# A change to a kernel

A Trainium2 kernel in Tile. Each change is traced through the code before it is run; then its result is given, and at the end why.

## The reference

~~~python
import jax, jax.numpy as jnp
from jax import lax
import numpy as np
D_MODEL = 2048
BATCH = 1
SEQ = 512
DEPTH = 1
HEAD_DIM = 64
A_HEADS = 8
A_WIDTH = A_HEADS * HEAD_DIM
DILATED_PAIRS = ((128, 1), (512, 4), (2048, 16))
B_WIDTH = 512
CONV_WIDTH = 31
C_Q_HEADS = 16
C_KV_HEADS = 2
C_WIDTH = C_Q_HEADS * HEAD_DIM
C_WINDOW = 128
MIX_WIDTH = A_WIDTH + B_WIDTH + C_WIDTH
IN_WIDTHS = (A_WIDTH, A_WIDTH, A_WIDTH,
             B_WIDTH, B_WIDTH,
             C_WIDTH, C_KV_HEADS * HEAD_DIM, C_KV_HEADS * HEAD_DIM)
IN_WIDTH = sum(IN_WIDTHS)
D_FF = -(-(8 * D_MODEL) // (3 * 256)) * 256
BLOCK = 128
EPS = 1e-6
kernel_name = "hybrid_dilated_conformer_swa_sink_block"
def _rms_norm(x, g):
    xf = x.astype(jnp.float32)
    y = xf * lax.rsqrt(jnp.mean(xf * xf, axis=-1, keepdims=True) + EPS)
    return (y * g.astype(jnp.float32)).astype(x.dtype)
def _layer_norm(x, g, b):
    xf = x.astype(jnp.float32)
    mu = jnp.mean(xf, axis=-1, keepdims=True)
    var = jnp.mean(jnp.square(xf - mu), axis=-1, keepdims=True)
    y = (xf - mu) * lax.rsqrt(var + EPS)
    return (y * g.astype(jnp.float32) + b.astype(jnp.float32)).astype(x.dtype)
def _band_attention(q, k, v, max_dist, sinks=None):
    N, L, Hq, hd = q.shape
    Hk = k.shape[2]
    G = Hq // Hk
    blk = min(BLOCK, L)
    nb = -(-L // blk)
    Lp = nb * blk
    C = blk + max_dist
    qb = jnp.pad(q, ((0, 0), (0, Lp - L), (0, 0), (0, 0))).reshape(N, nb, blk, Hk, G, hd)
    kp = jnp.pad(k, ((0, 0), (max_dist, Lp - L), (0, 0), (0, 0)))
    vp = jnp.pad(v, ((0, 0), (max_dist, Lp - L), (0, 0), (0, 0)))
    idx = jnp.arange(nb)[:, None] * blk + jnp.arange(C)[None, :]
    kb = kp[:, idx]
    vb = vp[:, idx]
    s = jnp.einsum('nbqhgd,nbkhd->nbhgqk', qb, kb,
                   preferred_element_type=jnp.float32) * (hd ** -0.5)
    qpos = jnp.arange(nb)[:, None] * blk + jnp.arange(blk)[None, :]
    kpos = idx - max_dist
    dist = qpos[:, :, None] - kpos[:, None, :]
    valid = (dist >= 0) & (dist <= max_dist) & (kpos[:, None, :] >= 0)
    s = jnp.where(valid[None, :, None, None], s, -jnp.inf)
    m = jnp.max(s, axis=-1)
    if sinks is not None:
        sk = sinks.astype(jnp.float32).reshape(Hk, G)[None, None, :, :, None]
        m = jnp.maximum(m, sk)
    p = jnp.exp(s - m[..., None])
    denom = jnp.sum(p, axis=-1)
    if sinks is not None:
        denom = denom + jnp.exp(sk - m)
    o = jnp.einsum('nbhgqk,nbkhd->nbqhgd', p, vb.astype(jnp.float32))
    denom_t = jnp.transpose(denom, (0, 1, 4, 2, 3))
    o = o / denom_t[..., None]
    lse = jnp.transpose(m, (0, 1, 4, 2, 3)) + jnp.log(denom_t)
    o = o.reshape(N, Lp, Hq, hd)[:, :L]
    lse = lse.reshape(N, Lp, Hq)[:, :L]
    return o, lse
def _dilated_mixture(q, k, v):
    B, S, H, hd = q.shape
    outs, lses = [], []
    for (w, d) in DILATED_PAIRS:
        def to_res(t):
            return t.reshape(B, S // d, d, H, hd).transpose(0, 2, 1, 3, 4).reshape(B * d, S // d, H, hd)
        o, lse = _band_attention(to_res(q), to_res(k), to_res(v), w // d)
        outs.append(o.reshape(B, d, S // d, H, hd).transpose(0, 2, 1, 3, 4).reshape(B, S, H, hd))
        lses.append(lse.reshape(B, d, S // d, H).transpose(0, 2, 1, 3).reshape(B, S, H))
    wts = jax.nn.softmax(jnp.stack(lses, axis=0), axis=0)
    return jnp.einsum('cbsh,cbshd->bshd', wts, jnp.stack(outs, axis=0))
def _conformer_conv(u, gate, conv_w, conv_b, ln_g, ln_b):
    h = u * jax.nn.sigmoid(gate)
    C = h.shape[-1]
    y = lax.conv_general_dilated(h, conv_w[:, None, :].astype(h.dtype), window_strides=(1,),
                                 padding=[(CONV_WIDTH - 1, 0)],
                                 dimension_numbers=('NWC', 'WIO', 'NWC'),
                                 feature_group_count=C)
    y = y + conv_b
    return jax.nn.silu(_layer_norm(y, ln_g, ln_b))
def setup_inputs(seed: int = 0) -> dict:
    key = jax.random.key(seed)
    ks = jax.random.split(key, 17)
    f32 = jnp.float32
    nrm = lambda k, shp: jax.random.normal(k, shp, dtype=f32)
    return {
        "x": nrm(ks[0], (BATCH, SEQ, D_MODEL)),
        "norm1_g": 1.0 + 0.02 * nrm(ks[1], (DEPTH, D_MODEL)),
        "w_in": nrm(ks[2], (DEPTH, D_MODEL, IN_WIDTH)) * D_MODEL ** -0.5,
        "a_q_g": 1.0 + 0.02 * nrm(ks[3], (DEPTH, HEAD_DIM)),
        "a_k_g": 1.0 + 0.02 * nrm(ks[4], (DEPTH, HEAD_DIM)),
        "conv_w": nrm(ks[5], (DEPTH, CONV_WIDTH, B_WIDTH)) * CONV_WIDTH ** -0.5,
        "conv_b": 0.02 * nrm(ks[6], (DEPTH, B_WIDTH)),
        "conv_ln_g": 1.0 + 0.02 * nrm(ks[7], (DEPTH, B_WIDTH)),
        "conv_ln_b": 0.02 * nrm(ks[8], (DEPTH, B_WIDTH)),
        "c_q_g": 1.0 + 0.02 * nrm(ks[9], (DEPTH, HEAD_DIM)),
        "c_k_g": 1.0 + 0.02 * nrm(ks[10], (DEPTH, HEAD_DIM)),
        "c_sinks": 0.5 * nrm(ks[11], (DEPTH, C_Q_HEADS)),
        "w_out": nrm(ks[12], (DEPTH, MIX_WIDTH, D_MODEL)) * MIX_WIDTH ** -0.5,
        "norm2_g": 1.0 + 0.02 * nrm(ks[13], (DEPTH, D_MODEL)),
        "w_gate": nrm(ks[14], (DEPTH, D_MODEL, D_FF)) * D_MODEL ** -0.5,
        "w_up": nrm(ks[15], (DEPTH, D_MODEL, D_FF)) * D_MODEL ** -0.5,
        "w_down": nrm(ks[16], (DEPTH, D_FF, D_MODEL)) * D_FF ** -0.5,
    }
def reference(x, norm1_g, w_in, a_q_g, a_k_g, conv_w, conv_b, conv_ln_g, conv_ln_b,
              c_q_g, c_k_g, c_sinks, w_out, norm2_g, w_gate, w_up, w_down):
    B, S, _ = x.shape
    splits = [int(s) for s in np.cumsum(IN_WIDTHS)[:-1]]
    for l in range(DEPTH):
        h = _rms_norm(x, norm1_g[l])
        proj = h @ w_in[l]
        aq, ak, av, bu, bg, cq, ck, cv = jnp.split(proj, splits, axis=-1)
        aq = _rms_norm(aq.reshape(B, S, A_HEADS, HEAD_DIM), a_q_g[l])
        ak = _rms_norm(ak.reshape(B, S, A_HEADS, HEAD_DIM), a_k_g[l])
        av = av.reshape(B, S, A_HEADS, HEAD_DIM)
        out_a = _dilated_mixture(aq, ak, av).reshape(B, S, A_WIDTH)
        out_b = _conformer_conv(bu, bg, conv_w[l], conv_b[l], conv_ln_g[l], conv_ln_b[l])
        cq = _rms_norm(cq.reshape(B, S, C_Q_HEADS, HEAD_DIM), c_q_g[l])
        ck = _rms_norm(ck.reshape(B, S, C_KV_HEADS, HEAD_DIM), c_k_g[l])
        cv = cv.reshape(B, S, C_KV_HEADS, HEAD_DIM)
        out_c, _ = _band_attention(cq, ck, cv, C_WINDOW - 1, sinks=c_sinks[l])
        out_c = out_c.reshape(B, S, C_WIDTH)
        mix = jnp.concatenate([out_a.astype(x.dtype), out_b.astype(x.dtype),
                               out_c.astype(x.dtype)], axis=-1)
        x = x + mix @ w_out[l]
        h2 = _rms_norm(x, norm2_g[l])
        x = x + (jax.nn.silu(h2 @ w_gate[l]) * (h2 @ w_up[l])) @ w_down[l]
    return x
_drawn_inputs = setup_inputs
def setup_inputs(seed=0):
    import zlib
    import numpy as np
    out = dict(_drawn_inputs(seed))
    spreads = {}
    factors = {'norm1_g': 6.191,
     'a_q_g': 8.0,
     'a_k_g': 8.0,
     'conv_b': 17.287,
     'conv_ln_g': 35.366,
     'conv_ln_b': 36.42,
     'c_q_g': 8.0,
     'c_k_g': 8.0,
     'c_sinks': 200.0,
     'norm2_g': 12.438}
    for name, (base, spread) in spreads.items():
        noise = np.random.default_rng([zlib.crc32(name.encode()), seed]).standard_normal(out[name].shape)
        drawn = base * np.exp(spread * noise) if base else spread * noise
        out[name] = __import__('jax').numpy.asarray(drawn.astype(out[name].dtype))
    for name, factor in factors.items():
        out[name] = (out[name] * factor).astype(out[name].dtype)
    return out
~~~

## The kernel

This version passes the check below. Parts that the changes do not touch are left out, as marked.

~~~python
from collections import defaultdict
from contextlib import ExitStack
import concourse.bass as bass
import concourse.tile as tile
from concourse import mybir
from concourse._compat import with_exitstack
from concourse.masks import make_identity
F32 = mybir.dt.float32
F32R = mybir.dt.float32r
I32 = mybir.dt.int32
AF = mybir.ActivationFunctionType
ALU = mybir.AluOpType
P = 128
T = 512
NT = T // P
D = 2048
KT = D // P
HD = 64
HALF = (slice(0, HD), slice(HD, 2 * HD))
EPS = 1e-6
BIG = -1.0e30
NF = 44
F_CHUNKS = [44]
N_IN = 30
HEAD4 = 4
TAPS = 31
NB = 4
OUT_ORDER = (list(range(16)), [n + o for n in range(6) for o in (0, 8)] + [6, 7, 14, 15])
TAP_TICKS = 1.72
SQ, VD, TD, EV = 3, 4, 2, 1
C_TICKS = (1, 6, 2, 2, 2, 2, 5, 1, 3)
A_TICKS = (0, 8, 2, 1, 3, 1, 3, 1, 2)
PROJ = ("bu0 bg0 bu1 bg1 cv ck cq0 bu2 cq3 cq1 cq5 bu3 cq2 bg2 cq7 "
        "bg3 ak2 cq4 ak0 av0 cq6 aq0 ak1 av1 aq1 av2 aq2 ak3 av3 aq3").split()
ROWS = "c0 c1 c2 c4 c5 c3 c7 c6 a0 a1 b2 b1 b0 b3 a2 a3".split()
N_SLOTS = 75
RAW_PLAIN = "22b sb 21 22a 11 sa 12".split()
RAW_BUFS = 7
RAW_EARLY = 5
SPLIT_BUFS = 3
X_AHEAD = 8
SPLIT_AHEAD = 2
ORDER = (5, 1, 7, 6, 2, 4, 3)
TH = T // 2
NJ = KT // 2
NP = NF // 2
GU_ORDER = [*range(1, 6), *range(7, NP), 0, 6]
STAY = (0, 6)
_A = [0, 0, 1, 2, 3, 4, 5, 6]
_B = [_A[n] + (6 if n == 0 else 7) for n in range(8)]
_C = [b + 8 for b in _B]
DOWN = [(n, *w) for ab in (zip(_A, _B), zip(_B, _C), zip(_C, [a + NP for a in _A])) for n, w in enumerate(ab)]
LAID = (5, 7, 6, 4, 3, 1, 2)
C_G1, C_G2, C_CW, C_CB, C_LG, C_LB, C_QK, C_SINK, C_ALL = 0, 16, 32, 156, 160, 164, 168, 172, 188
class Ticks:
    def __init__(self):
        self.now = 0
        self.due = defaultdict(list)
    def after(self, n, fn, *args):
        self.due[self.now + n].append((fn, args))
    def tick(self):
        for fn, args in self.due.pop(self.now, []):
            fn(*args)
        self.now += 1
    def drain(self):
        while self.due:
            self.tick()
class Heads(dict):
    def __init__(self, shared):
        super().__init__()
        self.shared = shared
    def __missing__(self, key):
        return self.shared[key]
@with_exitstack
def kernel_body(ctx: ExitStack, tc: tile.TileContext, xT, wi, wo, wgu, wd, cst_in, outT):
    nc = tc.nc
    cp = ctx.enter_context(tc.tile_pool(name="consts", bufs=1))
    wp = ctx.enter_context(tc.tile_pool(name="weights", bufs=1))
    sp = ctx.enter_context(tc.tile_pool(name="slots", bufs=N_SLOTS))
    ctx.enter_context(tc.manual_schedule())
    psum = {}
    def open_banks(**pools):
        if psum:
            psum.pop("stack").close()
        psum["stack"] = ctx.enter_context(ExitStack())
        for name, bufs in pools.items():
            psum[name] = psum["stack"].enter_context(
                tc.tile_pool(name=f"{name}{len(pools)}", bufs=bufs, space=bass.MemoryType.PSUM))
    open_banks(banks=8)
    ticks = Ticks()
    def slot(name, dt=F32, cols=T):
        return sp.tile([P, cols], dt, name=name, tag="s")
    def bank(name, cols=T):
        return psum["banks"].tile([P, cols], F32, name=name, tag="b")
# ... lines 95 to 99 left out
    def take(buf, key, n=1024):
        assert buf not in held
        held[buf] = key
        raws[key] = (wp.tile([P, 1024], F32, name=f"w{key}", tag=f"raw{buf}", bufs=1), n)
        return raws[key][0]
    def drop(key):
        for buf in [b for b, k in held.items() if k == key]:
            held.pop(buf)
        return raws.pop(key)
# ... lines 109 to 111 left out
    def group(name, m, n, blocks):
        key = {k: (k, name) for k in ("11", "12", "21", "22", "s")}
        for k in ("21", "22", "11", "12"):
            entries.append((k + "ab"[m] if k == "22" else k, key[k], blocks[k]))
        u = len(works)
        def add(to, a, b, last=None):
            def go():
                if to == a:
                    out = raws[key[to]][0]
                else:
                    out = take("s" + "ab"[m], key[to], n)
                nc.gpsimd.tensor_add(out[:, :n], raws[key[a]][0][:, :n], raws[key[b]][0][:, :n])
                if last:
                    drop(key[last])
            return go
# ... lines 127 to 136 left out
    def down_block(n, half, first, end):
        parts = [(first, min(end, NP)), (0, end - NP)] if first < NP else [(first - NP, end - NP)]
        return [bass.AP(tensor=wd.tensor, offset=wd.offset + (n * P * NF + half * NP + a) * P,
                        ap=[[NF * P, P], [1, (b - a) * P]]) for a, b in parts if b > a]
    for t, (n, first, end) in enumerate(DOWN):
        group(f"d{t}", t % 2, (end - first) * P, {f"{i + 1}{k + 1}": down_block(n + 8 * i, k, first, end)
                                                  for i in range(2) for k in range(2)})
    splits = {}
    at = {"entry": 0, "split": 0, "use": 0}
    def pump(limit):
        while at["entry"] < len(entries) and len(raws) < limit and entries[at["entry"]][0] not in held:
            buf, key, parts = entries[at["entry"]]
            t, o = take(buf, key, sum(p.shape[-1] for p in parts)), 0
            for part in parts:
                nc.sync.dma_start(t[:, o:o + part.shape[-1]], part)
                o += part.shape[-1]
            at["entry"] += 1
    def split_up_to(i):
        while at["split"] <= min(i, len(works) - 1):
# ... lines 156 to 158 left out
            hi = wp.tile([P, 1024], F32R, name=f"wh{u}", tag="hi", bufs=SPLIT_BUFS)
            lo = wp.tile([P, 1024], F32R, name=f"wl{u}", tag="lo", bufs=SPLIT_BUFS)
            if eng or "high" not in psum:
                eng = eng or nc.vector
                nc.scalar.copy(hi[:, :n], t[:, :n])
                eng.tensor_sub(lo[:, :n], t[:, :n], hi[:, :n].bitcast(F32))
            else:
                near = psum["high"].tile([P, 1024], F32R, name=f"wn{u}", tag="h")
# ... lines 167 to 171 left out
    def sums_now():
        for fn in sums.pop(at["use"], ()):
            fn()
    def next_unit():
        sums_now()
        u = at["use"]
        at["use"] += 1
        split_up_to(u + SPLIT_AHEAD)
        pump(RAW_EARLY if u < 20 else RAW_BUFS)
        return splits.pop(u)
    def mm3(out, wh, wl, xh, xl, start, stop):
        nc.tensor.matmul(out, wh, xh, start=start, stop=False)
        nc.tensor.matmul(out, wh, xl, start=False, stop=False)
        nc.tensor.matmul(out, wl, xh, start=False, stop=stop)
    cst = cp.tile([P, C_ALL], F32, name="cst")
    nc.scalar.dma_start(cst, cst_in)
    xs = []
    def load_first(k):
        x = slot(f"x{k}")
        nc.sync.dma_start(x, xT[k])
        xs.append(x)
    for k in range(X_AHEAD):
        load_first(k)
        u = k if k < 2 else k // 2 + 1
        if u < RAW_EARLY and (k < 2 or k % 2 == 0):
            pump(u + 1)
    nhalf = cp.tile([P, 8], F32, name="nhalf")
    nc.vector.memset(nhalf, -0.5)
    early = cp.tile([P, 1], F32, name="early")
    nc.scalar.activation(early, nhalf[:, :1], AF.Square)
    ident = cp.tile([P, P], F32, name="ident")
    make_identity(nc, ident)
    ones = cp.tile([P, 1], F32, name="ones")
    nc.vector.memset(ones, 1.0)
    bones = cp.tile([P, 2], F32, name="bones")
# ... lines 207 to 209 left out
    def col(i):
        return cst[:, i:i + 1]
    def stat_rows(out, src, rhs):
        for i in range(NT):
            nc.tensor.matmul(out[:, i], src[:, i * P:(i + 1) * P], rhs, start=True, stop=True)
    def spread(src4, name, b=None):
        b = bank(name) if b is None else b
        for i in range(NT):
            nc.tensor.transpose(b[:, i * P:(i + 1) * P], src4[:, i:i + 1].to_broadcast([P, P]), ident)
        return b
    def small(name, cols=NT):
        return cp.tile([P, cols], F32, name=name, tag="small", bufs=24)
# ... lines 222 to 224 left out
    gqk = cp.tile([P, 2], F32, name="gqk")
    nsink = cp.tile([P, 16], F32, name="nsink")
# ... lines 227 to 251 left out
    def scaled(x, g, tag, k):
        hi, lo = slot(f"{tag}h{k}", F32R), slot(f"{tag}l{k}", F32R)
        nc.scalar.activation(hi, x, AF.Copy, scale=g)
        nc.vector.scalar_tensor_tensor(lo, x, g, hi.bitcast(F32), op0=ALU.mult, op1=ALU.subtract)
        return hi, lo
    def add_square(acc, x, k, tag, eng=nc.gpsimd):
        if k == 0:
            nc.scalar.activation(acc, x, AF.Square)
        else:
            sq = slot(f"{tag}{k}")
            nc.scalar.activation(sq, x, AF.Square)
            eng.tensor_add(acc, acc, sq)
    def token_scale(acc, n, name, b=None):
        b = bank(name, NT) if b is None else b
        stat_rows(b[:, :, None], acc, ones)
        v, r = small(name + "v"), small(name + "r")
        nc.vector.tensor_scalar(v, b, 1.0 / n, EPS, op0=ALU.mult, op1=ALU.add)
        nc.gpsimd.tensor_tensor(r, v, nhalf[:, :NT], op=ALU.pow)
        return v, r
# ... lines 271 to 277 left out
    for k in range(KT):
        if k < 2 or k % 2 == 0:
            wh, wl = next_unit()
            o = 0
# ... lines 282 to 294 left out
    c64 = cp.tile([P, NT], F32, name="c64")
# ... lines 296 to 299 left out
    def project(name):
        b = bank(name)
        for half in range(2):
            wh, wl = next_unit()
            for kk in range(8):
                k = 8 * half + kk
                s = slice(kk * P, (kk + 1) * P)
                mm3(b, wh[:, s], wl[:, s], h_hi[k], h_lo[k], k == 0, k == KT - 1)
                if kk % 2 == 1:
                    ticks.tick()
        return b
    def spread_r1():
        b = spread(r1, "r1s")
        nc.scalar.copy(r1b, b)
    hconv, yconv = {}, {}
    def glu(j, bu, bg):
        t = slot(f"bg{j}")
        nc.vector.tensor_mul(t, bg, r1b)
        nc.scalar.activation(t, t, AF.Sigmoid)
        u = slot(f"bu{j}")
        nc.vector.tensor_mul(u, bu, r1b)
        nc.gpsimd.tensor_mul(u, u, t)
        hconv[j] = u
    def tap(j, i):
        w = TAPS - 1 - i
        c = col(C_CW + j * TAPS + w)
        if i == 0:
            yconv[j] = slot(f"y{j}")
            nc.vector.tensor_scalar(yconv[j], hconv[j], c, col(C_CB + j), op0=ALU.mult, op1=ALU.add)
        else:
            nc.vector.scalar_tensor_tensor(yconv[j][:, i:], hconv[j][:, :T - i], c, yconv[j][:, i:],
                                           op0=ALU.mult, op1=ALU.add)
        if i == TAPS - 1:
            hconv.pop(j)
    ln = {}
    def ln_sum():
        s = slot("lns")
        nc.vector.tensor_add(s, yconv[0], yconv[1])
        nc.vector.tensor_add(s, s, yconv[2])
        nc.vector.tensor_add(s, s, yconv[3])
        ln["s"] = s
    def ln_mean():
        b = bank("lnm", NT)
        stat_rows(b[:, :, None], ln.pop("s"), ones)
        ln["mu"] = small("mu")
        nc.vector.tensor_scalar(ln["mu"], b, 1.0 / 512, None, op0=ALU.mult)
    def ln_center():
        b = spread(ln["mu"], "mus")
        for j in range(NB):
            nc.vector.tensor_sub(yconv[j], yconv[j], b)
    def ln_square():
        ln["s"] = slot("lnv")
        for j in range(NB):
            add_square(ln["s"], yconv[j], j, "lq", nc.vector)
    def ln_var():
        ln["r"] = token_scale(ln.pop("s"), 512, "lv")[1]
    def ln_out(mix):
        b = spread(ln["r"], "lrs")
        for j in range(NB):
            nc.vector.tensor_mul(yconv[j], yconv[j], b)
        for j in range(NB):
            nc.scalar.activation(yconv[j], yconv[j], AF.Silu, bias=col(C_LB + j), scale=col(C_LG + j))
            mix[f"b{j}"] = yconv[j]
    def head_scales(b, name, then):
        raw = slot(name + "raw")
        nc.scalar.copy(raw, b)
        def flip():
            b2 = bank(name + "f")
            for i in range(NT):
                nc.tensor.transpose(b2[:, i * P:(i + 1) * P], raw[:, i * P:(i + 1) * P], ident)
            ticks.after(1, square, b2)
        def square(b2):
            sq = slot(name + "sq")
            nc.scalar.activation(sq, b2, AF.Square)
            ticks.after(1, total, sq)
        def total(sq):
            v = cp.tile([P, NT, 2], F32, name=name + "v", tag="hsv", bufs=3)
            nc.vector.tensor_reduce(v.rearrange("p a b -> p (a b)"), sq.rearrange("p (a b) -> p a b", b=HD),
                                    axis=mybir.AxisListType.X, op=ALU.add)
            nc.vector.tensor_add(v, v, c64[:, :, None].to_broadcast([P, NT, 2]))
            ticks.after(1, power, v)
        def power(v):
            r = cp.tile([P, NT, 2], F32, name=name + "r", tag="hsr", bufs=4)
            nc.gpsimd.tensor_tensor(r, v, nhalf.rearrange("p (a b) -> p a b", b=2), op=ALU.pow)
            then(r)
# ... lines 385 to 387 left out
        def then(r):
            box["rq"] = r
# ... lines 390 to 392 left out
        def high():
            hi = slot(f"{name}hi", F32R)
            nc.scalar.copy(hi, raw)
            ticks.after(1, low, hi)
        def low(hi):
            lo = slot(f"{name}lo", F32R)
            nc.vector.tensor_sub(lo, raw, hi.bitcast(F32))
            for h in range(2):
                nc.sync.dma_start(q[h][HALF[h]].bitcast(F32), hi[HALF[h]].bitcast(F32))
                nc.sync.dma_start(q[h][HALF[1 - h]].bitcast(F32), lo[HALF[h]].bitcast(F32))
        ticks.after(1, high)
    def do_k(box, b, name, gi):
        def then(r):
            ticks.after(2, widen, r)
# ... lines 407 to 409 left out
        def widen(r):
            wide = slot(name + "wide")
            nc.scalar.copy(wide.rearrange("p (a b c) -> p a b c", a=NT, b=2),
                           r[:, :, :, None].to_broadcast([P, NT, 2, HD]))
            ticks.after(1, flip, wide)
        def flip(wide):
            b2 = bank(name + "t")
            for i in range(NT):
                nc.tensor.transpose(b2[:, i * P:(i + 1) * P], wide[:, i * P:(i + 1) * P], ident)
            ticks.after(1, scale, b2)
        def scale(b2):
            for h in range(2):
                both.append(slot(f"{name}{h}"))
                nc.vector.scalar_tensor_tensor(both[h][HALF[h]], raw[HALF[h]], gqk[HALF[h], gi:gi + 1], b2[HALF[h]],
                                               op0=ALU.mult, op1=ALU.mult)
            ticks.after(1, twin)
        def twin():
            for h in range(2):
                nc.sync.dma_start(both[h][HALF[1 - h]], both[h][HALF[h]])
            ticks.after(TD, high)
        def high():
            box["k"] = [(slot(f"{name}h{h}", F32R), slot(f"{name}l{h}", F32R)) for h in range(2)]
            for h in range(2):
                nc.scalar.copy(box["k"][h][0], both[h])
            ticks.after(1, low)
        def low():
            for h, (hi, lo) in enumerate(box["k"]):
                nc.vector.tensor_sub(lo, both[h], hi.bitcast(F32))
# ... lines 438 to 440 left out
        def flip():
            b2 = bank(name + "t")
            for i in range(NT):
                nc.tensor.transpose(b2[:, i * P:(i + 1) * P], vs[:, i * P:(i + 1) * P], ident)
            ticks.after(1, high, b2.rearrange("p (a b c) -> p a b c", a=NT, b=2))
        def high(src):
            box["v"] = [slot(f"{name}{h}", F32R).rearrange("p (a b c) -> p a b c", a=NT, b=2) for h in range(2)]
            for h in range(2):
                nc.scalar.copy(box["v"][h][:, :, h], src[:, :, h])
            ticks.after(1, low, src)
        def low(src):
            for h, v in enumerate(box["v"]):
                nc.vector.tensor_sub(v[:, :, 1 - h], src[:, :, h], v[:, :, h].bitcast(F32))
        box["v at"] = ticks.now + VD + 3
        ticks.after(VD, flip)
    UNITS = {
# ... lines 457 to 459 left out
    TBANKS = {
# ... lines 461 to 464 left out
    def attention(kind, box, mix, mi, heads):
# ... lines 466 to 471 left out
        def head(h):
            es = {}
            d = cp.tile([P, 4, NT], F32, name=f"{name}d{h}", tag="soft", bufs=6)
            mx, nm, den, rd = (d[:, i] for i in range(4))
            banks = {}
            def scores(u):
                q = box["q"][h]
                kh, kl = box["k"][h]
                b = banks[u] = bank(f"{name}s{h}{u}")
                for i, k0, n, o in us[u]:
                    qs, ks = slice(i * P, (i + 1) * P), slice(k0, k0 + n)
                    nc.tensor.matmul(b[:, o:o + n], q[:, qs], kh[:, ks], start=True, stop=False)
                    nc.tensor.matmul(b[:, o:o + n], q[:, qs], kl[:, ks], start=False, stop=True)
            def top(u):
                b, rq = banks[u], box["rq"]
                s = slice(us[u][0][0], us[u][-1][0] + 1)
                for i, k0, n, o in reversed(us[u]):
                    nc.vector.tensor_tensor_reduce(b[:, o:o + n], b[:, o:o + n], mask[:, mw - n:],
                                                   op0=ALU.add, op1=ALU.max, scale=1.0, scalar=-3.0e38,
                                                   accum_out=mx[:, i:i + 1])
                nc.vector.scalar_tensor_tensor(nm[:, s], mx[:, s], -1.0, rq[:, s, h], op0=ALU.mult, op1=ALU.mult)
                if kind == "c":
                    nc.vector.tensor_scalar(nm[:, s], nm[:, s], nsink[:, heads[h]:heads[h] + 1], None, op0=ALU.min)
            def exps(u):
                b, rq = banks.pop(u), box["rq"]
                e = es[u] = slot(f"{name}e{h}{u}")
                s = slice(us[u][0][0], us[u][-1][0] + 1)
                for i, k0, n, o in us[u]:
                    acc = dict(accum_out=den[:, i:i + 1]) if kind == "c" else {}
                    nc.scalar.activation(e[:, o:o + n], b[:, o:o + n], AF.Exp, bias=nm[:, i:i + 1],
                                         scale=rq[:, i, h:h + 1], **acc)
                if kind == "c":
                    nc.scalar.activation(mx[:, s], nm[:, s], AF.Exp, bias=col(C_SINK + heads[h]))
            def norm(u):
                e = es[u]
                s = slice(us[u][0][0], us[u][-1][0] + 1)
                if kind == "c":
                    nc.vector.tensor_add(den[:, s], den[:, s], mx[:, s])
                else:
                    for i, k0, n, o in us[u]:
                        nc.vector.scalar_tensor_tensor(e[:, o:o + n], e[:, o:o + n], 1.0, mult_a[:, T - n:],
                                                       op0=ALU.mult, op1=ALU.mult, accum_out=den[:, i:i + 1])
                nc.vector.reciprocal(rd[:, s], den[:, s])
                for i, k0, n, o in us[u]:
                    nc.gpsimd.tensor_scalar(e[:, o:o + n], e[:, o:o + n], rd[:, i:i + 1], None, op0=ALU.mult)
            ph, pl = {}, {}
            def block(i, j):
                for u, un in enumerate(us):
                    for ii, k0, n, o in un:
                        if ii == i:
                            f = o + j * P - k0
                            return es[u][:, f:f + P]
            def flip(t):
                b = bank(f"{name}t{h}{t}")
                o = 0
                for j, i0, i1 in TBANKS[kind][t]:
                    for i in range(i0, i1 + 1):
                        nc.tensor.transpose(b[:, o:o + P], block(i, j), ident)
                        o += P
                ticks.after(ev, high, t, b, o)
            def high(t, b, o):
                ph[t] = slot(f"{name}ph{h}{t}", F32R)
                nc.scalar.copy(ph[t][:, :o], b[:, :o])
                ticks.after(EV, low, t, b, o)
            def low(t, b, o):
                pl[t] = slot(f"{name}pl{h}{t}", F32R)
                nc.vector.tensor_sub(pl[t][:, :o], b[:, :o], ph[t][:, :o].bitcast(F32))
            def weigh():
# ... lines 540 to 542 left out
                for t, tb in enumerate(TBANKS[kind]):
                    o = 0
                    for j, i0, i1 in tb:
                        n = (i1 + 1 - i0) * P
                        out = b[:, i0 * P:(i1 + 1) * P]
                        v = vals[:, j].rearrange("p a b -> p (a b)")
                        last = t == len(TBANKS[kind]) - 1 and j == tb[-1][0]
                        nc.tensor.matmul(out, v, ph[t][:, o:o + n], start=first, stop=False, skip_group_check=True)
                        nc.tensor.matmul(out, v, pl[t][:, o:o + n], start=False, stop=last, skip_group_check=True)
# ... lines 552 to 554 left out
            def out_high(b):
                if h == 0:
                    st["mix"] = slot(f"mix_{mi}")
                nc.scalar.copy(st["mix"][HALF[h]], b[HALF[1 - h]])
                ticks.after(EV, out_rows, b)
            def out_rows(b):
                m = st["mix"]
                nc.vector.tensor_add(m[HALF[h]], m[HALF[h]], b[HALF[h]])
                if h == 1:
                    mix[mi] = m
                    if late:
                        ticks.after(1, split_mix, mi)
            at_v = (len(us) - 1) * step + s1 + sx + s2 + fl + len(TBANKS[kind]) - 1 + ev + EV + we
            t0 = max(ticks.now + ready, head_at[0], box["q at"] - s1, box["k at"], box["v at"] - at_v)
            head_at[0] = t0 + every
            t0 -= ticks.now
            for u in range(len(us)):
                tu = t0 + u * step
                ticks.after(tu, scores, u)
                ticks.after(tu + s1, top, u)
                ticks.after(tu + s1 + sx, exps, u)
                ticks.after(tu + s1 + sx + s2, norm, u)
            for t in range(len(TBANKS[kind])):
                ticks.after(t0 + (len(us) - 1) * step + s1 + sx + s2 + fl + t, flip, t)
            ticks.after(t0 + at_v, weigh)
        head(0)
# ... lines 581 to 583 left out
    def split_mix(name):
        if name not in m_hi:
            m = mix.pop(name)
            hi, lo = slot(f"mh_{name}", F32R), slot(f"ml_{name}", F32R)
            nc.scalar.copy(hi, m)
            nc.vector.tensor_sub(lo, m, hi.bitcast(F32))
            m_hi[name], m_lo[name] = hi, lo
# ... lines 591 to 595 left out
    for n, (j, i) in enumerate(taps):
        ticks.after(3 + int(n * TAP_TICKS), tap, j, i)
    t_ln = 4 + int(len(taps) * TAP_TICKS)
    ticks.after(t_ln, ln_sum)
    ticks.after(t_ln + 2, ln_mean)
# ... lines 601 to 607 left out
    for name in PROJ[HEAD4:]:
# ... lines 609 to 622 left out
        if what == "k":
            do_k(box, b, name, 1 if kind == "c" else 0)
        elif what == "v":
            do_v(box, b, name)
        else:
# ... lines 628 to 636 left out
    def load_x(i):
        if i < KT:
            n = OUT_ORDER[0][i]
            xr[n] = slot(f"xr{n}")
            nc.sync.dma_start(xr[n], xT[n])
    ops = {}
    x2d = {n: tc.dram_tile([P, T], F32, name=f"x2d{n}") for n in range(KT)}
    def halves(t):
        return t[:, :TH], t[:, TH:]
    def operand(q, j, src):
        t = ops[q, j] = slot(f"h{q}_{j}", F32R)
        hi, lo = halves(t)
        nc.scalar.copy(hi, src)
        nc.vector.tensor_sub(lo, src, hi.bitcast(F32))
    h2, tops = {}, {}
    def residual(n, b, half):
        if half == 0:
            t = x2[n] = xr.pop(n)
            nc.vector.tensor_add(t, t, b)
            return
        t = x2[n]
        nc.vector.tensor_add(t, t, b)
        nc.sync.dma_start(x2d[n], t)
        ticks.after(0, scale_x2, n)
    def scale_x2(n):
        t = x2.pop(n)
        h2[n], sq = slot(f"h2_{n}"), slot(f"sr{n}")
        nc.scalar.activation(h2[n], t, AF.Copy, scale=col(C_G2 + n))
        nc.scalar.activation(sq if n else ssum2, t, AF.Square)
        ticks.after(1, add_x2, n, sq)
# ... lines 667 to 684 left out
            ticks.after(1, eng.tensor_add, ssum2, ssum2, sq)
    def operands(j, *made):
        for q, src in made:
            operand(q, j, src)
    def split_rows(k):
        for name in ROWS[k:k + 3]:
            if name in mix:
                split_mix(name)
    load_x(0)
    load_x(1)
    late.append(True)
    for half in range(2):
        for i, n in enumerate(OUT_ORDER[half]):
            if half == 1 and i == 2:
                ticks.drain()
                b = None
                open_banks(banks=4, high=2)
            b = bank(f"o{half}_{n}")
            wh, wl = next_unit()
            for kk in range(8):
                k = 8 * half + kk
                row = ROWS[k]
                while row not in m_hi and row not in mix:
                    ticks.tick()
                split_rows(k)
                s = slice(kk * P, (kk + 1) * P)
                mm3(b, wh[:, s], wl[:, s], m_hi[row], m_lo[row], kk == 0, kk == 7)
                if kk % 4 == 3 or i == 0:
                    ticks.tick()
            residual(n, b, half)
            if half == 0:
                load_x(i + 2)
                if i >= 8 and ROWS[i] in mix:
                    split_mix(ROWS[i])
        for row in ROWS[8 * half:8 * half + 8]:
            if half == 0:
                m_hi.pop(row), m_lo.pop(row)
    m_hi = m_lo = r1b = mult_a = bias_a = bias_c = None
    r2b = cp.tile([P, 3 * TH], F32, name="r2b")
    R_12, R_21, R_1, R_2 = r2b[:, :T], r2b[:, TH:], r2b[:, :TH], r2b[:, TH:T]
    n2 = {}
    outs = [bank(f"out{i}") for i in range(4)]
    def norm2a():
        n2["b"] = psum["high"].tile([P, 1024], F32, name="n2s", tag="h")
        n2["r"] = token_scale(ssum2, D, "n2", n2["b"][:, :NT])[1]
    def norm2b():
        b = spread(n2["r"], "r2s", n2.pop("b")[:, T:])
        nc.scalar.copy(R_12, b)
        nc.scalar.copy(r2b[:, T:], b[:, :TH])
    acts = {}
    od = {p: tc.dram_tile([P, 7 * T], F32, name=f"od{p}") for p in range(NP)}
    evacs, extras = [], []
    flip = [1]
    def run(queue):
        for fn, *args in queue.pop(0) if queue else ():
            fn(*args)
    def later(n, fn, *args, queue=evacs):
        while len(queue) <= n:
            queue.append([])
        queue[n].append((fn, *args))
    class Block:
        def __init__(self, name, m):
            self.name = name
            self.banks = dict(zip((5, 1, 7, 6), outs if m == 0 else (outs[3], outs[1], outs[2], outs[0])))
            self.banks.update({3: self.banks[5], 4: self.banks[7], 2: self.banks[1]})
        def multiply(self, q, w, xs, first=0, last=True):
            wh, wl = w
            b = self.banks[q]
            at = [(x, slice(j * P, (j + 1) * P)) for j, x in enumerate(xs, first)]
            begin = first == 0 and q in (5, 1, 6, 7)
            for low in ((0, 1) if flip[0] else (1, 0)):
                for x, s in at:
                    out, lhs, rhs = (b[:, TH:], wl, x[:, :TH]) if low else (b, wh, x)
                    nc.tensor.matmul(out, lhs[:, s], rhs, start=begin, stop=last and low == flip[0] and x is xs[-1],
                                     skip_group_check=True)
                    begin = False
            flip[0] = 1 - flip[0]
            if last:
                later(0, self.done, q)
        def both(self, q, out):
            nc.vector.tensor_reduce(out, self.banks[q].rearrange("p (a b) -> p b a", a=2),
                                    axis=mybir.AxisListType.X, op=ALU.add)
        def add(self, q, out, first=None, sign=nc.vector.tensor_add):
            main, rest = halves(self.banks[q])
            sign(out, out if first is None else first, main)
            sign(out, out, rest)
    class Wide(Block):
        def __init__(self, p, m, gate):
            super().__init__(f"{'gu'[m]}{p}", m)
            self.p, self.gate = p, gate
        def done(self, q):
            if q == 1:
                self.u = slot(f"{self.name}u")
                self.u1, self.u2 = halves(self.u)
                self.both(1, self.u1)
            elif q == 7:
                self.l, self.r = slot(f"{self.name}l"), slot(f"{self.name}r")
                self.both(7, self.r[:, :TH])
                self.add(5, self.r[:, :TH], sign=nc.vector.tensor_sub)
            elif q == 6:
                self.add(6, self.u2, self.u1)
                nc.gpsimd.tensor_sub(self.r[:, :TH], self.r[:, :TH], self.u2)
            elif q == 2:
                self.both(2, self.r[:, TH:])
                self.finish(self.r, self.gate and self.gate.r)
            elif q == 4:
                c21 = self.l[:, TH:]
                main, rest = halves(self.banks[4])
                nc.vector.tensor_sub(c21, main, self.u2)
                nc.vector.tensor_add(c21, c21, rest)
            elif q == 3:
                self.add(3, self.l[:, :TH], self.u2)
                self.u = self.u1 = self.u2 = None
                self.finish(self.l, self.gate and self.gate.l)
                if self.gate:
                    for n, piece in ((0, self.sums1), (1, self.piece3), (3, self.piece1), (4, self.sums2),
                                     (5, self.piece2), (8, self.piece4)):
                        later(n, piece, queue=extras)
        def finish(self, t, gate):
            nc.gpsimd.tensor_mul(t, t, gate if gate is not None else R_21)
            if gate is None:
                later(0, nc.scalar.activation, t, t, AF.Silu, queue=extras)
                later(1, nc.gpsimd.tensor_mul, t, t, R_21, queue=extras)
        def sums1(self):
            self.gate = None
            self.ta, self.tb = slot(f"{self.name}ta"), slot(f"{self.name}tb")
            (c12, c21), (c22, c11), (n1, n3) = halves(self.l), halves(self.r), halves(self.ta)
            nc.gpsimd.tensor_sub(n1, c11, c12)
            nc.gpsimd.tensor_sub(n3, c12, c22)
        def sums2(self):
            (c12, c21), (c22, c11) = halves(self.l), halves(self.r)
            (n1, n3), (n2, n4) = halves(self.ta), halves(self.tb)
            nc.gpsimd.tensor_sub(n2, n3, c11)
            nc.gpsimd.tensor_add(n4, n2, c21)
        def piece(self, at, src):
            n = src.shape[-1] // TH
            near = psum["high"].tile([P, 1024], F32R, name=f"{self.name}n{at}", tag="h")[:, :n * TH]
            nc.scalar.copy(near, src)
            for k in range(n):
                q, s = LAID[at + k], slice(k * TH, (k + 1) * TH)
                t = slot(f"a{q}_{self.p}", F32R)
                nc.scalar.copy(t[:, :TH], src[:, s])
                nc.vector.tensor_sub(t[:, TH:], src[:, s], near[:, s].bitcast(F32))
                if self.p in STAY:
                    acts[q, self.p] = t
                if self.p != STAY[1]:
                    later(0, nc.sync.dma_start, od[self.p][:, (at + k) * T:(at + k + 1) * T], t.bitcast(F32),
                          queue=extras)
        def piece1(self):
            self.piece(0, self.ta)
        def piece2(self):
            self.piece(2, self.tb)
            self.ta = self.tb = None
        def piece3(self):
            self.piece(4, self.r)
        def piece4(self):
            self.piece(6, self.l[:, TH:])
            self.l = self.r = None
    y = {}
    def load_y(t):
        if t < len(DOWN):
            for n in (DOWN[t][0], DOWN[t][0] + 8):
                y[t, n] = slot(f"y{t}_{n}")
                nc.sync.dma_start(y[t, n], x2d[n])
    class Down(Block):
        def __init__(self, t):
            super().__init__(f"d{t}", t % 2)
            self.n = DOWN[t][0]
            self.out = outT if t >= 16 else x2d
            self.tail = t == len(DOWN) - 1
            self.y1, self.y2 = y.pop((t, self.n)), y.pop((t, self.n + 8))
        def store(self, n, t, cols):
            def go():
                nc.sync.dma_start(self.out[n][:, cols], t[:, cols])
            if self.tail:
                go()
            else:
                later(0, go, queue=extras)
        def done(self, q):
            one, two = slice(0, TH), slice(TH, T)
            if q == 1:
                self.u = slot(f"{self.name}u")
                self.u1, self.u2 = halves(self.u)
                self.both(1, self.u1)
            elif q == 7:
                self.add(7, self.y2[:, two])
                self.add(5, self.y2[:, two], sign=nc.vector.tensor_sub)
            elif q == 6:
                self.add(6, self.u2, self.u1)
                nc.gpsimd.tensor_sub(self.y2[:, two], self.y2[:, two], self.u2)
                nc.gpsimd.tensor_sub(self.y2[:, one], self.y2[:, one], self.u2)
                nc.gpsimd.tensor_add(self.y1[:, two], self.y1[:, two], self.u2)
                self.u = self.u1 = self.u2 = None
                self.store(self.n + 8, self.y2, two)
            elif q != 5:
                t, n, cols = {2: (self.y1, self.n, one), 4: (self.y2, self.n + 8, one), 3: (self.y1, self.n, two)}[q]
                self.add(q, t[:, cols])
                self.store(n, t, cols)
    def load_act(q, pairs):
        for j in pairs:
            if (q, j) in acts or j == STAY[1]:
                continue
            acts[q, j] = slot(f"a{q}_{j}", F32R)
            at = LAID.index(q)
            nc.sync.dma_start(acts[q, j].bitcast(F32), od[j % NP][:, at * T:(at + 1) * T])
    blk = gate = None
    for g in range(2 * NP + len(DOWN)):
        t = g - 2 * NP
        if t < 0:
            p, m = GU_ORDER[g // 2], g % 2
            blk = Wide(p, m, gate if m else None)
            gate = blk if m == 0 else None
        else:
            n, first, end = DOWN[t]
            blk = Down(t)
        for i, q in enumerate(ORDER):
            sums_now()
            run(evacs)
            w = next_unit()
            if g == 0 and ticks.due:
                for first in (0, NJ // 2):
                    blk.multiply(q, w, [ops[q, j] for j in range(first, first + NJ // 2)], first, first > 0)
                    ticks.tick()
            elif t < 0:
                blk.multiply(q, w, [ops[q, j] for j in range(NJ)])
            else:
                blk.multiply(q, w, [acts[q, j] for j in range(first, end)])
            if g == 0 and i in (2, 3):
                (norm2a, norm2b)[i - 2]()
            if t == -1:
                for j in range(NJ):
                    ops.pop((q, j))
                later(1, load_act, q, range(*DOWN[0][1:]), queue=extras)
            elif 0 <= t < len(DOWN) - 1:
                for j in range(first, DOWN[t + 1][1]):
                    acts.pop((q, j))
                later(1, load_act, q, range(end, DOWN[t + 1][2]), queue=extras)
            if t >= -1 and i == 3:
                load_y(t + 1)
            run(extras)
    while evacs or extras:
        run(evacs)
        run(extras)
    ticks.drain()
def _layout(i):
    import numpy as np
    f = {k: np.asarray(v) for k, v in i.items()}
    x = f["x"][0]
    xT = np.ascontiguousarray(x.T).reshape(KT, P, T)
    w = f["w_in"][0].reshape(KT, P, -1)
    at = {"a": {"q": 0, "k": 512, "v": 1024}, "b": {"u": 1536, "g": 2048}, "c": {"k": 3584, "v": 3712}}
    tiles = []
    for name in PROJ:
        kind, what, j = name[0], name[1], int(name[2:] or 0)
        if kind + what == "cq":
            o = 2560 + HD * j
            tiles.append([*range(o, o + HD), *range(o + 8 * HD, o + 9 * HD)])
        else:
            o = at[kind][what] + P * j
            tiles.append(range(o, o + P))
    cols = np.concatenate([np.asarray(list(t)) for t in tiles])
    w = w[:, :, cols].reshape(KT, P, N_IN, P)
    head = w[:, :, :HEAD4].reshape(8, 2, P, HEAD4, P).transpose(0, 2, 1, 3, 4).reshape(8, P, 1024)
    rest = w[:, :, HEAD4:].reshape(2, 8, P, N_IN - HEAD4, P).transpose(3, 0, 2, 1, 4).reshape(-1, P, 1024)
    wi = np.concatenate([head, rest])
    rows = []
    for name in ROWS:
        kind, j = name[0], int(name[1:])
        if kind == "c":
            o = 1024 + HD * j
            rows += [*range(o, o + HD), *range(o + 8 * HD, o + 9 * HD)]
        else:
            o = (512 if kind == "b" else 0) + P * j
            rows += range(o, o + P)
    wo = f["w_out"][0][np.asarray(rows)].reshape(2, 8, P, KT, P)
    wo = np.ascontiguousarray(wo.transpose(3, 0, 2, 1, 4)).reshape(2 * KT, P, 1024)
    gu = [f[n][0].reshape(2, 8, P, NF, P).transpose(3, 0, 2, 1, 4) for n in ("w_gate", "w_up")]
    wgu = np.ascontiguousarray(np.stack(gu, axis=1)).reshape(4 * NF, P, 1024)
    wd, at = [], 0
    for n in F_CHUNKS:
        part = f["w_down"][0][at * P:(at + n) * P].reshape(n, P, KT, P)
        wd.append(part.transpose(2, 1, 0, 3).reshape(-1))
        at += n
    wd = np.concatenate(wd).reshape(NF * P, D)
    def per_channel(v, n):
        return v.reshape(n, P).T
    def per_dim(v):
        return np.tile(v, 2)[:, None]
    cst = np.concatenate([
        per_channel(f["norm1_g"][0], KT), per_channel(f["norm2_g"][0], KT),
        f["conv_w"][0].T.reshape(NB, P, TAPS).transpose(1, 0, 2).reshape(P, NB * TAPS),
        per_channel(f["conv_b"][0], NB), per_channel(f["conv_ln_g"][0], NB), per_channel(f["conv_ln_b"][0], NB),
        per_dim(f["a_q_g"][0]), per_dim(f["a_k_g"][0]), per_dim(f["c_q_g"][0]), per_dim(f["c_k_g"][0]),
        np.broadcast_to(f["c_sinks"][0], (P, 16)),
    ], axis=1)
    assert cst.shape == (P, C_ALL)
    return {"xT": xT, "wi": wi, "wo": wo, "wgu": wgu, "wd": wd, "cst": np.ascontiguousarray(cst)}
def kernel(**inputs):
    import numpy as np
    import concourse.bacc as bacc
    from concourse.bass_utils import run_bass_kernel_spmd
    arrays = {f"in_{n}": np.ascontiguousarray(a) for n, a in _layout(inputs).items()}
    nc = bacc.Bacc("TRN2", target_bir_lowering=False, num_devices=1)
    args = [nc.dram_tensor(n, a.shape, mybir.dt.from_np(a.dtype), kind="ExternalInput").ap()
            for n, a in arrays.items()]
    out = nc.dram_tensor("out_T", (KT, P, T), F32, kind="ExternalOutput").ap()
    with tile.TileContext(nc) as tc:
        kernel_body(tc, *args, out)
    r = run_bass_kernel_spmd(nc, [arrays], core_ids=[0])
    got = r.results[0]["out_T"].reshape(D, T)
    return np.ascontiguousarray(got.T).reshape(1, T, D)
~~~

## The check

Each version is built for the chip and then run in the instruction-level simulator with its race detector on. The run must end, and the outputs must be finite and agree with the reference within bounds. A version can fail by a data race, a semaphore race, a deadlock, NaN or inf, wrong values, a read of memory that it has not written, or a refusal by the build. The simulator fills memory that was never written with NaN and refuses most reads of bytes that still belong to an earlier tile. Tile gives a tile its slot at its first write; tiles of one tag take their slots in the order in which the code first writes them, while other ready work may be reordered; a deadlock over slots is found when the kernel is built. The race detector takes semaphore waits and drains, with what follows from them, as order. Queue order serves between TensorE's matmuls and transposes, except in the row-tile case below; on another engine it does not order a compute instruction's write after an earlier compute instruction's read, whatever the distance. It also counts as data races, when nothing orders them, two engines on one PSUM bank and 32-partition quadrant, reads included; two matmuls from different row tiles of one tiling mode into one bank and quadrant; and two Pool instructions in which different Q7 cores both read or both write the same 16 partitions, the cores being counted from each operand's start partition. A wait on an engine's compute instruction covers its earlier compute instructions. Most reads of SBUF or PSUM bytes last written under another tensor's name are refused, padding included.

## Change 1, to the kernel above

~~~diff
--- before.py
+++ after.py
@@ -911,10 +911,13 @@
                 blk.multiply(q, w, [acts[q, j] for j in range(first, end)])
             if g == 0 and i in (2, 3):
                 (norm2a, norm2b)[i - 2]()
-            if t == -1:
+            if t == -2 and i in (3, 5):
+                load_act(ORDER[i // 4], range(*DOWN[0][1:]))
+            elif t == -1:
                 for j in range(NJ):
                     ops.pop((q, j))
-                later(1, load_act, q, range(*DOWN[0][1:]), queue=extras)
+                if i < len(ORDER) - 2:
+                    later(1, load_act, ORDER[i + 2], range(*DOWN[0][1:]), queue=extras)
             elif 0 <= t < len(DOWN) - 1:
                 for j in range(first, DOWN[t + 1][1]):
                     acts.pop((q, j))
~~~

### Trace

1. The hunk, line by line.
- `if t == -2 and i in (3, 5): load_act(ORDER[i // 4], range(*DOWN[0][1:]))` is new. It runs at once, not through `extras`, and touches `acts`, tag "s" slots (75), the `od` DRAM tiles and the sync queue.
- `if t == -1:` becomes `elif`, still popping `ops[q, j]`.
- The queued load in that arm now takes `ORDER[i + 2]` under `i < len(ORDER) - 2`, instead of `q`.

2. Coverage of q. `ORDER = (5, 1, 7, 6, 2, 4, 3)`. At t = -2, i=3 gives `ORDER[0]` = 5 and i=5 gives `ORDER[1]` = 1. At t = -1, i = 0..4 gives 7, 6, 2, 4, 3. All seven appear once, and `DOWN[0]` = (0, 0, 6), so pairs 0..5 are loaded. The last load, q=3, is queued at i=4 and runs at i=5 of g=43, before g=44 uses it. Coverage closes.

3. Which block is running. 2*NP = 44, so t = -2 is g=42 and t = -1 is g=43. `GU_ORDER` ends `..., 0, 6`: g=40 and 41 are p=0 (gate, up), while g=42 and 43 are p=6. Pairs 1..5 come first in `GU_ORDER`, so their `od` rows were written long before. Pair 0 has only just finished its matmuls.

4. When is pair 0 produced? At g=41, i=6, `multiply` queues `later(0, self.done, q)` for q=3. It runs in `run(evacs)` at g=42, i=0, and queues in `extras`: 0 sums1, 1 piece3, 3 piece1, 4 sums2, 5 piece2, 8 piece4. `run(extras)` pops one entry at the end of each iteration. Hence in g=42: sums1 at i=0, piece3 at i=1, piece1 at i=3, sums2 at i=4, piece2 at i=5; piece4 falls at g=43, i=1. With `LAID = (5, 7, 6, 4, 3, 1, 2)`, piece3 makes q=3 and 1, piece1 makes 5 and 7, piece2 makes 6 and 4, and piece4 makes 2.

5. Load of q=1 at g=42, i=5: is `(1, 0)` in `acts`? piece3 ran at the end of i=1, and `if self.p in STAY: acts[q, self.p] = t` set it. The `continue` skips pair 0; pairs 1..5 read written rows. Closed by that line.

6. Load of q=5 at g=42, i=3: is `(5, 0)` in `acts`? The call stands before the same iteration's `run(extras)`, and piece1 is the entry that this `run(extras)` pops. So `(5, 0)` is absent and 0 is not `STAY[1]`. `load_act` therefore makes a slot and issues `nc.sync.dma_start(acts[q, j].bitcast(F32), od[j % NP][:, at * T:(at + 1) * T])` with j=0, at=0: `od0` columns 0..511.

7. Who wrote `od0[:, 0:512]` by then? The only writer is the DMA queued by `piece`. For p=0 only piece3's stores, columns 2048..3071, have been issued (at i=2). piece1 queues the store of columns 0..511 with `later(0, ...)` during `run(extras)` at i=3, so it is issued at i=4. The load precedes it in the code, so dependency tracking makes the store wait for the read, not the reverse. The DMA reads DRAM bytes that nobody has written, on every schedule.

8. Does the bad tile reach the product? piece1 then sets `acts[5, 0] = t`, replacing the reference. g=44 multiplies the right tile, and the loaded one has no reader. Wrong values do not follow; the unwritten read itself remains.

9. Remaining loads at t = -1. q=7 runs at g=43, i=1, after piece1; q=6 at i=2, after piece2; q=2 at i=3, after piece4 at i=1; q=4 and q=3 come later. Each finds `(q, 0)` in `acts`. These close.

10. Slots: does the earlier load deadlock? At the q=1 load: `ops` 56, pair 0 acts 4, `l` and `tb` of p=0, `u` and `r` of p=6, five loads of q=5 and five of q=1, making 74. piece2's two tiles make 76, so the second must wait. The eight `ops[5, *]` are freed by g=43, i=0 matmuls. Their weights were split two units ahead, at i=5 before piece2 (part of `split_up_to` is left out), and their bank `outs[3]` was emptied by done(6) at i=4. The wait can be met, so no cycle is shown.

11. Weighing. The certain fault is the read of `od0[:, 0:512]` before its first write. A slot deadlock is only possible, and a NaN would sit in a tile without readers. The forecast is a refused read of unwritten memory.

Verdict before the run: it reads memory that it has not written, or goes out of bounds (chance of passing: 9 in 100).

### Result

The version produced NaN or inf.

~~~text
NonfiniteError: od0_5893 has 65536 nan elements, 100%
~~~

## Trying a fix

Steps 6 and 7 found this fault. The message's od0 is pair 0's DRAM tile, and its 65536 NaN elements are the 128 rows of columns 0..511, read for q=5 at g=42, i=3, before `piece1` supplies `(5, 0)` and its store is issued.

~~~diff
--- before.py
+++ after.py
@@ -912,6 +912,6 @@
             if g == 0 and i in (2, 3):
                 (norm2a, norm2b)[i - 2]()
-            if t == -2 and i in (3, 5):
-                load_act(ORDER[i // 4], range(*DOWN[0][1:]))
+            if t == -2 and i in (4, 5):
+                load_act(ORDER[i - 4], range(*DOWN[0][1:]))
             elif t == -1:
                 for j in range(NJ):
~~~

At i=4 `piece1` has already set `acts[5, 0]`, so `load_act` skips pair 0 and reads only pairs 1 to 5; i=5 still loads q=1. The tile count from i=5 onward is no higher than in the version that built, about 74 of 75 before `piece2`. Only the order of the q=5 loads against `piece1`'s two tiles changes. The remaining risk is a slot cycle or a second fault that the NaN hid. Chance of passing: 88 in 100.

The patched version passed the check.

The pass confirms that one iteration's delay removes the read; nothing was run on a chip. It cures the fault and gives up only that iteration of q = 5's lead. The forecast's "Only the order of the q=5 loads against `piece1`'s two tiles changes" is false: pair 0's load is gone, and the others now follow the `next_unit()` of i = 4. Skipping pair 0 inside `load_act` is another place to mend.

## Why change 1 failed

The code decides the case: `(q, j) in acts` stands for a tile kept on chip only once `piece` has entered it. For pair 0 the test therefore also depends on where the call stands against `run(extras)`; pair 6, the other one in `STAY`, is skipped by `j == STAY[1]` at any time.

In the kernel before the change, q = 5's load was queued at g = 43, i = 0 and ran at i = 1, after `piece1`, so the same test skipped pair 0.

By the code, a chip would read stale bytes into a tile that nothing uses, since `acts[q, self.p] = t` replaces it.

The trace in hindsight. Steps 6 and 7 decided it. Step 11's "a refused read of unwritten memory" is false as to form: the run reported NaN in the read's source. Its "a NaN would sit in a tile without readers" agrees with step 8, but the check still stopped at the source. Step 10's sum of 74 recounts (56 + 4 + 2 + 2 + 10), on the unprinted assumption that `r` and `ta` of p = 0 are freed at last use, and it leaned on partly left-out `split_up_to`. Its "five loads of q=5" leaves out the sixth, the `acts[5, 0]` load of step 6; 74 holds only if that tile, which has no reader, is already free. The program reached the simulator, so the slot doubt did not stop the build. The patched version keeps both early loads in g = 42, at i = 4 and 5, without pair 0.

To carry over. When a load is moved earlier and skips resident tiles by a dictionary test, check that the code which enters those tiles has already run at the new call. Otherwise the test does not skip them, and where their store is issued only after that code, as here, the load reads the spilled copy before its store.
